# A change to a kernel

A Trainium2 kernel in raw Bass. Each change is traced through the code before it is run; then its result is given, and at the end why.

## The inputs

From the reference program:

~~~python
D_MODEL = 1024
BATCH = 1
SEQ = 256
DEPTH = 2
SSM_GROUPS = 32
SSM_GROUP_CH = 16
SSM_WIDTH = SSM_GROUPS * SSM_GROUP_CH
SSM_STATE = 64
DT_MIN = 0.001
DT_MAX = 0.1
N_HEADS = 8
HEAD_DIM = 64
ATTN_WIDTH = N_HEADS * HEAD_DIM
MOBA_BLOCK = 256
MOBA_TOPK = 3
Q_BLOCK = 128
ROPE_THETA = 10000.0
D_IN = SSM_WIDTH + 3 * ATTN_WIDTH + 2 * D_MODEL
N_GROUPS = 4
EXPERTS_PER_GROUP = 8
N_EXPERTS = N_GROUPS * EXPERTS_PER_GROUP
EXPERT_TOPK = 2
D_EXPERT = 512
EXPERT_ROWS = 256
NORM_EPS = 1e-6
kernel_name = "hybrid_s5_moba_hmoe_trunk"
~~~

The reference program's inputs, by name, type and shape:

~~~text
x: float32 [1, 256, 1024]
norm1_g: float32 [2, 1024]
w_in: float32 [2, 1024, 4096]
ssm_a_re: float32 [2, 32, 64]
ssm_a_im: float32 [2, 32, 64]
ssm_log_dt: float32 [2, 32]
ssm_b_re: float32 [2, 32, 64, 16]
ssm_b_im: float32 [2, 32, 64, 16]
ssm_c_re: float32 [2, 32, 16, 64]
ssm_c_im: float32 [2, 32, 16, 64]
ssm_d: float32 [2, 512]
w_glu: float32 [2, 512, 2048]
q_norm_g: float32 [2, 64]
k_norm_g: float32 [2, 64]
w_attn: float32 [2, 512, 1024]
w_out: float32 [2, 1024, 1024]
norm2_g: float32 [2, 1024]
router_w_group: float32 [2, 1024, 4]
router_b_group: float32 [2, 4]
router_w_expert: float32 [2, 1024, 32]
router_b_expert: float32 [2, 32]
w_gate_up: float32 [2, 32, 1024, 1024]
w_down: float32 [2, 32, 512, 1024]
~~~

## The kernel

This version passes the check below. Parts that the changes do not touch are left out, as marked.

~~~python
import math
from contextlib import ExitStack
import numpy as np
import concourse.bass as bass
from concourse import mybir
F32 = mybir.dt.float32
I32 = mybir.dt.int32
U32 = mybir.dt.uint32
ALU = mybir.AluOpType
ACT = mybir.ActivationFunctionType
AX = mybir.AxisListType
P = 128
DEPTH = 2
D = 1024
SEQ = 256
NT = SEQ // P
KC = D // P
# ... lines 18 to 23 left out
EXPERTS, EGROUPS, EPG = 32, 4, 8
FF = 512
SLOTS = 64
LANE = 32
TRIO = 3
UNITS = (EXPERTS + TRIO - 1) // TRIO
DUO = TRIO * (UNITS - 1)
UNIT_STEPS = 3 * UNITS
BRANCH = UNITS - 3
SLOT = 4096
RING = 9
OV_BLOCKS = 12
OV_PAIRS = OV_BLOCKS // 2
# ... lines 37 to 43 stand in the diff
ROUND15 = 1.5 * 2.0 ** 8
TWO_PI = 6.2831850
LOG2_E = 1.4426950408889634
LN2_HIGH = 0.693359375
# ... lines 48 to 62 left out
def constants():
# ... lines 64 to 81 left out
    put("lane", 1 + np.arange(P) % LANE + LANE * (np.arange(P) < LANE))
# ... lines 83 to 106 left out
def trunk(nc, x, norm1_g, w_in, ssm_a_re, ssm_a_im, ssm_log_dt, ssm_b_re, ssm_b_im, ssm_c_re, ssm_c_im,
# ... lines 108 to 110 left out
    def sb(name, cols, dt=F32):
        return ctx.enter_context(nc.sbuf_tensor(name, [P, cols], dt))[:]
    per, ahead = {}, {}
    def signal(name, times=1, start=0):
        sem = ctx.enter_context(nc.semaphore(name))
        per[sem.name], ahead[sem.name] = times, start
        return sem
    def at(sem, rnd, k):
        return rnd * per[sem.name] + k + ahead[sem.name]
    def counted(sem, rnd):
        return Counted(at(sem, rnd, 0), per[sem.name])
    ps = ctx.enter_context(nc.psum_tensor("ps", [P, 8, 512], F32))[:]
    xs = sb("xs", NT * D).rearrange("p (t d) -> p t d", t=NT)
# ... lines 124 to 177 left out
    def wide_slot(i):
        return slot_cols(i).rearrange("p (k n) -> p k n", n=D)
# ... lines 180 to 195 left out
    y1, y2, y3 = a_(128), a_(128), a_(128)
# ... lines 197 to 230 left out
    xT = xs.rearrange("p t (h c s) -> p t h c s", h=2, c=4)[:, :, 0]
    ybuf = xs.rearrange("p t (h n) -> p t h n", h=2)[:, :, 1]
    back = route_cols.rearrange("p (t s) -> p t s", t=NT)
    match = lent[:, 0:256]
    pick = match
    backT = lent[:, 256:512].rearrange("p (t s) -> p t s", t=NT)
    act_buf = rope_cols
    ffT = early.rearrange("p (c s) -> p c s", c=4)
    x_rows = hT_all.rearrange("p (t k q) -> p t k q", t=NT, k=KC)
    x_cols = xs.rearrange("p t (q k) -> p t k q", k=KC)
    act_rows = ffT
    a_ = region(7 * SLOT)
    ov_sel = a_(OV_BLOCKS * NJ).rearrange("p (b j) -> p b j", b=OV_BLOCKS)
    ov_tmp = a_(OV_BLOCKS * NJ).rearrange("p (b j) -> p b j", b=OV_BLOCKS)
# ... lines 245 to 258 stand in the diff
    unit_used = signal("unit_used", UNIT_STEPS, UNIT_STEPS)
    ov_used = signal("ov_used", 3 * OV_PAIRS, 1)
    stored = signal("stored", 64)
    act_order, std_ready, rstd_ready = signal("act_order"), signal("std_ready"), signal("rstd_ready", 2)
# ... lines 263 to 265 left out
    u_mm, uT_ready, k_mm = (signal(n) for n in ("u_mm", "uT_ready", "k_mm"))
# ... lines 267 to 275 left out
    bu_done, scanned, rotated, carried = signal("bu_done", 8), signal("scanned", 8), signal("rotated", 32), signal("carried", 4)
    saved, y_square = signal("saved", 4), signal("y_square", 16)
    y_done, y_ready, gelu_in, gelu_tanh, z_ready = (signal(n, 16 if n == "gelu_tanh" else 8) for n in ("y_done", "y_ready", "gelu_in", "gelu_tanh", "z_ready"))
    gate_mm, gate_out = signal("gate_mm", 6), signal("gate_out", 8)
# ... lines 280 to 286 stand in the diff
    f_ready, expanded = signal("f_ready"), signal("expanded", 4)
    bt_mm, ct_mm, b_ready, c_ready = signal("bt_mm"), signal("ct_mm"), signal("b_ready", 4), signal("c_ready", 3)
    logits_mm, group_max, group_exp, top_diff, top_exp = (signal(n, k) for n, k in (
# ... lines 290 to 292 left out
    spared = signal("spared", 2)
    x_rows_ready = signal("x_rows_ready", 2)
    first_rows, first_xT = signal("first_rows"), signal("first_xT")
# ... lines 296 to 315 stand in the diff
    wattn_d = w_attn.rearrange("l (k p) n -> l p k n", p=P)
    wglu_d = w_glu.rearrange("l (k p) n -> l p k n", p=P)
    wout_d = w_out.rearrange("l (k p) n -> l p k n", p=P)
    wgu_d = w_gate_up.rearrange("l e (p k) n -> (l e) p k n", p=P)
    wdn_d = w_down.rearrange("l e (p k) n -> (l e) p k n", p=P)
    U0, V0, GS, GA = 0, D, 2 * D, 3 * D
    def flat(ap):
        return ap.rearrange("o p c n -> (o p) c n")
    def expert_part(index, i):
        if i >= 2 * TRIO:
            return flat(wdn_d[bass.ds(index, 1)])
        return flat(wgu_d[bass.ds(index, 1), :, 4 * (i // TRIO):4 * (i // TRIO) + 4, :])
# ... lines 328 to 335 stand in the diff
            def load_rows(i, w, k, c):
                sp.dma_start(wide_slot(i), flat(w[one_layer, :, k:k + 4, c:c + D])).then_inc(landed[i], 16)
            def load_glu(i, k):
# ... lines 339 to 342 left out
            def load_expert(i, index):
                sp.dma_start(wide_slot(i), expert_part(index, i)).then_inc(landed[i], 16)
            def load_setup(dst, src):
                sp.dma_start(dst, src).then_inc(setup_in, 16)
# ... lines 347 to 354 stand in the diff
            for i in range(2):
                sp.dma_start(wide_slot(i)[:, :, 512:D], flat(win_d[one_layer, :, 4 * i:4 * i + 4, 512:D])).then_inc(landed[i], 16)
            for r, b in enumerate((ssm_b_re, ssm_b_im)):
                load_setup(b_raw[:, r], b[one_layer].rearrange("o (i g) s h -> (o g s) i h", g=2))
            for r, c in enumerate((ssm_c_re, ssm_c_im)):
                load_setup(c_raw[:, r], c[one_layer].rearrange("o (q g) h s -> (o g h) q s", q=QUADS))
            for w, g in enumerate((q_norm_g, k_norm_g)):
                load_setup(qk_gain[:, w], g[one_layer].to_broadcast([P, HD]))
            if l:
                sp.wait_ge(unit_used, at(unit_used, l, -1))
            load_rows(2, win_d, 0, V0)
            load_rows(3, win_d, 4, V0)
            if l:
                sp.wait_ge(x_sum, at(x_sum, l - 1, 4))
                sp.dma_start(lent, consts[:, 2 * P:6 * P]).then_inc(const_in, 16)
# ... lines 370 to 407 left out
            sp.dma_start(wide_slot(9), expert_part(l * EXPERTS + DUO, 0)).then_inc(landed[9], 16)
            sp.dma_start(wide_slot(10), expert_part(l * EXPERTS + DUO + 1, 0)).then_inc(landed[10], 16)
            def load_piece(i, index, a, b, sem):
                sp.dma_start(wide_slot(i)[:, a:b], expert_part(index, i)[:, a:b]).then_inc(sem, 16)
            duo, second = l * EXPERTS + DUO, l * EXPERTS + TRIO
            for n, (part, a, b) in enumerate(((0, 0, 1), (0, 1, 2), (0, 2, 4), (1, 0, 2), (1, 2, 4))):
                if n in (0, 1, 3):
                    sp.wait_ge(freed, at(freed, l, (1, 2, 0, 3)[n]))
                else:
                    sp.wait_ge(unit_used, at(unit_used, l, part + 1))
# ... lines 418 to 420 left out
            sp.wait_ge(unit_used, at(unit_used, l, 3))
# ... lines 422 to 424 left out
            sp.wait_ge(unit_used, at(unit_used, l, 4))
            sp.sem_inc(settled, 1)
            for part in (1, 2):
                sp.wait_ge(unit_used, at(unit_used, l, 4 + part))
# ... lines 429 to 431 left out
            def load_home(u, home):
                sp.dma_start(wide_slot(home), expert_part(l * EXPERTS + (u - 1) * TRIO, 0)).then_inc(landed[home], 16)
            def load_rest(u):
                first = l * EXPERTS + (u - 1) * TRIO
                for part in range(3):
                    sp.wait_ge(unit_used, at(unit_used, l, u * 3 + (part - 2)))
# ... lines 438 to 452 left out
            with sp.If(most > 0):
                sp.wait_ge(ov_listed, at(ov_listed, l, 1))
                sp.wait_ge(over["match"], at(over["match"], l, 1))
                sp.sem_inc(settled, 1)
                sp.wait_ge(unit_used, at(unit_used, l, 3 * BRANCH))
                sp.sem_inc(settled, 1)
                with sp.Fori(0, OV_PAIRS) as i:
                    sp.wait_ge(ov_used, at(ov_used, l, i * 3))
                    for e in range(2):
                        expert = sp.value_load(ov_ids[0:1, bass.ds(i * 2 + e, 1)], min_val=0, max_val=EXPERTS - 1)
                        for part in range(3):
                            slot = TRIO * part + e
                            sp.dma_start(wide_slot(slot or 9), expert_part(l * EXPERTS + expert, slot)).then_inc(ov_landed, 16)
                sp.wait_ge(ov_used, at(ov_used, l, 3 * OV_PAIRS))
# ... lines 467 to 471 left out
            load_home(UNITS - 2, 9)
            load_rest(UNITS - 2)
            last = l * EXPERTS + (UNITS - 2) * TRIO
            load_expert(0, last)
            sp.wait_ge(unit_used, at(unit_used, l, 3 * (UNITS - 2) + 1))
            sp.sem_inc(settled, 1)
            for e in (1, 2):
                load_expert(e, last + e)
# ... lines 480 to 510 stand in the diff
                    mm = pe.transpose(ps[:, k // 2, (k % 2) * SEQ + t * P:(k % 2) * SEQ + (t + 1) * P],
                                      xs[:, t, k * P:(k + 1) * P], const("ident"))
                if k % 2:
                    mm.then_inc(hT_mm, 1)
# ... lines 515 to 535 left out
            mm.then_inc(ct_mm, 1)
        pe.sem_inc(unit_used, ahead[unit_used.name])
        pe.sem_inc(ov_used, ahead[ov_used.name])
        pe.wait_ge(zeroed, 1)
# ... lines 540 to 552 stand in the diff
                    for c in range(4):
# ... lines 554 to 561 stand in the diff
                    mm = pe.matmul(ps[:, 6, t * P:(t + 1) * P], const("ones"), diag[:, t], start=True, stop=True)
                mm.then_inc(spread_mm, 1)
            def project_qk(which):
                if which == "q":
                    pe.wait_ge(hT_ready, at(hT_ready, l, KC))
                bank, slot, col = {"q": (0, 0, 512), "k": (2, 2, 0)}[which]
                for k in range(KC):
                    if k % 4 == 0:
                        weights(slot + k // 4, 0)
                    for t in range(NT):
                        mm = pe.matmul(ps[:, bank + t], hT[:, k, t * P:(t + 1) * P],
                                       wide_slot(slot + k // 4)[:, k % 4, col:col + 512], start=(k == 0), stop=(k == KC - 1))
                mm.then_inc(k_mm if which == "k" else front_used, 1)
            def project_v(t):
# ... lines 576 to 578 left out
                for k in range(KC):
                    mm = pe.matmul(ps[:, 6 + t], hT[:, k, t * P:(t + 1) * P], wide_slot(2 + k // 4)[:, k % 4, 512:D],
                                   start=(k == 0), stop=(k == KC - 1))
                if t == NT - 1:
                    mm.then_inc(front_used, 1)
            def scan_input(k):
# ... lines 585 to 592 left out
                for part in range(2):
                    for j in range(4):
                        r = slice(32 * j, 32 * j + 32)
# ... lines 596 to 726 left out
            def project_out(t, half, ks=range(KC)):
# ... lines 728 to 731 left out
                for k in ks:
                    if t == 0 and half == 0 and k % 4 == 0:
                        weights(9 + k // 4, 0)
                    mm = pe.matmul(ps[:, WO_BANK[t] + half], hT[:, k, t * P:(t + 1) * P],
                                   wide_slot(9 + k // 4)[:, k % 4, 512 * half:512 * half + 512], start=(k == 0), stop=(k == KC - 1))
                if KC - 1 in ks:
                    mm.then_inc(front_used if t and half else wo_done, 1)
            def project_last(part, ks):
                for k in ks:
                    c = 512 + 256 * part
                    mm = pe.matmul(ps[:, (7, 5)[part], 0:256], hT[:, k, P:2 * P], wide_slot(9 + k // 4)[:, k % 4, c:c + 256],
                                   start=(k == 0), stop=(k == KC - 1))
                if KC - 1 in ks:
                    mm.then_inc((wo_done, front_used)[part], 1)
            def turn_x(t, half, part=None):
                pe.wait_ge(x_mid, at(x_mid, l, 2 * t + half + 1 + (part or 0)))
                first = 4 * half + 2 * (part or 0)
                for c in range(first, first + (4 if part is None else 2)):
                    bank = 1 if t and c >= 6 else 2 * t + half
                    mm = pe.transpose(ps[:, bank, (c % 4) * P:(c % 4 + 1) * P], xs[:, t, c * P:(c + 1) * P], const("ident"))
                mm.then_inc(x_turned, 1)
            def route(t, half, part=None):
# ... lines 754 to 760 left out
                for k in range(first, first + (4 if part is None else 2)):
                    mm = pe.matmul(ps[:, LOGIT_BANK[t], 0:36], hT[:, k, t * P:(t + 1) * P], router_w[:, k],
                                   start=(k == 0), stop=(k == KC - 1))
                if half and part != 0:
                    mm.then_inc(logits_mm, 1)
            def positions(t):
                pe.wait_ge(assigned, at(assigned, l, t + 1))
                if t == 0 and l:
                    pe.wait_ge(const_in, at(const_in, l, 16))
                pe.matmul(ps[:, 1, 32 * t:32 * t + 32], const("upto"), assign[:, t], start=(t == 0), stop=False, skip_group_check=True)
                if t == 0:
                    pe.matmul(ps[:, 1, 32:96], const("ones"), wide(assign[:, 0], 1, [2, EXPERTS]), start=False, stop=False, skip_group_check=True)
                else:
                    pe.matmul(ps[:, 1, 64:96], const("ones"), assign[:, 1], start=False, stop=True, skip_group_check=True).then_inc(pos_mm, 1)
            def keep_x(t):
# ... lines 776 to 785 stand in the diff
            setup_inputs_matrix(l)
            project_v(0)
            setup_outputs_matrix(l)
            project_v(1)
            gate(0, range(0, 2))
            scan_input(0)
            gate(0, range(2, KC))
# ... lines 793 to 800 left out
            gate(6, range(4, KC))
# ... lines 802 to 833 left out
            pe.wait_ge(x_mid, at(x_mid, l, 2))
# ... lines 835 to 839 left out
            project_last(0, range(4, KC))
            route(1, 0)
            project_last(1, range(4, KC))
# ... lines 843 to 850 left out
            def gather(S, i, ks=range(KC)):
                if 0 in ks:
                    pe.wait_ge(S["match"], at(S["match"], l, i + 1))
                for k in ks:
# ... lines 855 to 863 left out
            def activations(S, i, last=False):
                if last:
# ... lines 866 to 869 left out
                mm.then_inc(S["ffT_mm"], 1)
                pe.wait_ge(S["back"], at(S["back"], l, i + 1))
                for t in range(NT):
                    mm = pe.transpose(ps[:, 1, t * P:(t + 1) * P], back[:, t], const("ident"))
                mm.then_inc(S["backT_mm"], 1)
# ... lines 875 to 889 stand in the diff
                        slot = TRIO * part + e
                        if slot == 1 and experts == 2:
                            pe.wait_ge(landed[10], at(landed[10], l, 16 * (front_loads[10] + 1)))
# ... lines 893 to 899 left out
                def tail(n):
                    pe.wait_ge(tail_in[n], at(tail_in[n], l, TRIO * 16))
                for h in range(2):
                    if first and h == 0:
                        pe.wait_ge(first_xT, at(first_xT, l, 1))
                    else:
                        pe.wait_ge(main["xT"], at(main["xT"], l, 2 * i + (h + 1)))
                    if h and last and l < DEPTH - 1:
                        setup_vectors(l + 1)
                    if not (h and last):
                        arrived(h)
                    for k in range(4 * h, 4 * h + 4):
                        if first and k == 2:
                            gather_first(range(4, KC), 2, main["gathered"])
                            pe.wait_ge(main["xT"], at(main["xT"], l, 1))
                        if last and k in (4, 6, 7):
                            tail((4, 6, 7).index(k))
                        for half in range(2):
                            for n in range(4):
                                r = slice(LANE * n, LANE * (n + 1))
                                mm = pe.matmul(ps[r, half], xT[:, k // 4, k % 4, r], lane_cols(n, TRIO * h, k % 4, half),
                                               start=(k == 0), stop=(k == KC - 1), skip_group_check=True)
                        if first and k in (0, 1, 5):
                            mm.then_inc(freed, 1)
                    mm.then_inc(unit_used, 1)
                if not last:
                    gather(main, i + 1)
                activations(main, i, last)
                if not last:
                    pe.wait_ge(main["xT"], at(main["xT"], l, 2 * i + 4))
                def down(c, half):
                    for n in range(4):
                        r = slice(LANE * n, LANE * (n + 1))
                        mm = pe.matmul(ps[r, 2 + half], ffT[:, c, r], lane_cols(n, 2 * TRIO, c, half),
# ... lines 934 to 956 stand in the diff
                    for half in range(2):
                        for e in range(2):
                            rows_e = slice(SLOTS * e, SLOTS * (e + 1))
                            mm = pe.matmul(ps[rows_e, half], xT[:, k // 4, k % 4, rows_e],
                                           wide_slot((TRIO * (k // 4) + e) or 9)[:, k % 4, 512 * half:512 * half + 512],
                                           start=(k == 0), stop=(k == KC - 1), skip_group_check=True)
# ... lines 963 to 967 left out
                for half in range(2):
                    for c in range(4):
                        for e in range(2):
                            rows_e = slice(SLOTS * e, SLOTS * (e + 1))
                            mm = pe.matmul(ps[rows_e, 2 + half], ffT[:, c, rows_e],
                                           wide_slot(2 * TRIO + e)[:, c, 512 * half:512 * half + 512],
                                           start=(c == 0), stop=(c == 3), skip_group_check=True)
                    mm.then_inc(ov_used if half else S["y0_mm"], 1)
                scatter(S, i)
            def trio_lanes(i, odd=False):
                spare = pe.value_load(spare_at[0:1, bass.ds(i, 1)], min_val=0, max_val=SLOT * (TRIO - 1))
                spare_0 = pe.value_load(spare9_at[0:1, bass.ds(i, 1)], min_val=0, max_val=SLOT * 9) if odd else spare
                def lane_cols(n, base, k, half):
                    if n > 0:
                        slot = 9 if odd and base + n == 1 else base + n - 1
                        return wide_slot(slot)[:, k, 512 * half:512 * half + 512]
                    return pool_all[:, bass.ds((spare if base else spare_0) + (SLOT * base + D * k + 512 * half), 512)]
                return lane_cols
            def duo_lanes(n, base, k, half):
                slot = base + n // 2
                home = 9 if slot == 0 else 10 if slot == 1 else slot
                return wide_slot(home)[:, k, 512 * half:512 * half + 512]
            def gather_first(ks, bank, sem):
                for k in ks:
# ... lines 992 to 996 left out
            pe.wait_ge(main["match"], at(main["match"], l, 1))
# ... lines 998 to 1011 left out
            with pe.If(most > 0):
# ... lines 1013 to 1017 left out
                pe.wait_ge(over["xT"], at(over["xT"], l, per[over["xT"].name]))
                pe.sem_inc(settled, 1)
            with pe.Else():
                for n in ("gathered", "ffT_mm", "backT_mm", "y0_mm"):
                    pe.sem_inc(over[n], per[over[n].name])
# ... lines 1023 to 1026 left out
            unit(UNITS - 1, TRIO, trio_lanes(UNITS - 2), last=True, turn=UNITS // 2)
            if l < DEPTH - 1:
                norm(l + 1)
    @block.scalar
    def _(act):
# ... lines 1032 to 1041 left out
        def norm_squares(n):
            for t in range(NT):
                act.activation(junk[:, t], xs[:, t], ACT.Square, accum_out=ssq[:, t:t + 1]).then_inc(act_order, 1)
                A.add()
            act.wait_ge(act_order, A.value())
            act.wait_ge(const_in, 16)
            act.activation(std, ssq, ACT.Sqrt, bias=const("eps"), scale=1.0 / D).then_inc(std_ready, 1)
# ... lines 1049 to 1058 left out
            act.activation(turn_b[:, h], turn_a[:, h], ACT.Sin, scale=TWO_PI / 2).then_inc(act_order, 1)
            act.wait_ge(act_order, A.next())
            act.activation(turn_b[:, h], turn_b[:, h], ACT.Square).then_inc(half_ready, 1)
            act.activation(sinT[:, 8 * h:8 * h + 8], turn_a[:, h], ACT.Sin, scale=TWO_PI).then_inc(stepped, 1)
# ... lines 1063 to 1069 stand in the diff
            setup_one(l)
            setup_steps(0)
            setup_steps(1)
            setup_sines(l, 0)
# ... lines 1074 to 1089 left out
            def save(k):
                act.wait_ge(scanned, at(scanned, l, k + 1))
                act.copy(edge[:, k], wst[:, :, :, HALF - 1]).then_inc(saved, 1)
            def square(k):
                act.wait_ge(y_ready, at(y_ready, l, k + 1))
                act.activation(y2, y1, ACT.Square, scale=math.sqrt(GELU_CUBE)).then_inc(y_square, 1)
# ... lines 1096 to 1110 left out
            def probs_turned(b):
                act.wait_ge(p_turned, at(p_turned, l, b + 1))
                for n in range(2):
                    act.copy(probs[:, n * 512:(n + 1) * 512], ps[:, (0, 2, 0)[b] + n]).then_inc(pT_ready, 1)
# ... lines 1115 to 1152 left out
            for n in range(2):
                act.copy(qT[:, 2 * n:2 * n + 2].rearrange("p c s -> p (c s)"), ps[:, n]).then_inc(qT_ready, 1)
            square(4)
            act.wait_ge(qk_turned, at(qk_turned, l, 2))
            for n in range(2):
                act.copy(kT[:, 2 * n:2 * n + 2].rearrange("p c s -> p (c s)"), ps[:, n]).then_inc(kT_ready, 1)
# ... lines 1159 to 1177 left out
            for t in range(NT):
                act.wait_ge(mixT_mm, at(mixT_mm, l, 2 * t + 1))
                act.copy(hT[:, 0:4, t * P:(t + 1) * P], ps[:, 2].rearrange("p (c s) -> p c s", c=4)).then_inc(mixT_act, 1)
            def x_square(t, half, a=0, b=512):
                c = slice(512 * (half > 0) + a, 512 * (half > 0) + b)
                act.activation(rope_cols[:, 0:b - a], xs[:, t, c], ACT.Square, accum_out=mid_ss[:, t, half:half + 1]).then_inc(act_order, 1)
# ... lines 1184 to 1188 left out
            for t in range(NT):
                act.wait_ge(x_mid, at(x_mid, l, 2 * t + 1))
                x_square(t, 0)
                act.activation(ssq[:, t:t + 1], mid_ss[:, t, 0:1], ACT.Identity, bias=const("eps"), scale=1.0 / D).then_inc(act_order, 1)
                biased = A.next()
                x_out(t, 0, 4)
                act.wait_ge(x_mid, at(x_mid, l, 2 * t + 2))
                act.wait_ge(act_order, biased)
                if t:
                    x_square(t, 1, 0, 256)
                    act.activation(ssq[:, t:t + 1], mid_ss[:, t, 1:2], ACT.Identity, bias=ssq[:, t:t + 1], scale=1.0 / D).then_inc(act_order, 1)
                    act.wait_ge(act_order, A.next())
                    x_out(t, 1, 2)
                    act.wait_ge(x_mid, at(x_mid, l, 5))
# ... lines 1203 to 1205 left out
                act.activation(std[:, t:t + 1], mid_ss[:, t, 1 + t:2 + t], ACT.Sqrt, bias=ssq[:, t:t + 1], scale=1.0 / D).then_inc(mid_std, 1)
# ... lines 1207 to 1216 left out
            if l < DEPTH - 1:
                load_rows(l + 1)
            def unit(S, i, gate_up_done):
                gate_up_done()
                act.activation(act_buf, ps[:, 0], ACT.Tanh, scale=0.5).then_inc(S["tanh"], 1)
                act.wait_ge(S["ffT_mm"], at(S["ffT_mm"], l, i + 1))
                act.copy(ffT.rearrange("p c s -> p (c s)"), ps[:, 0]).then_inc(S["ffT"], 1)
                act.wait_ge(S["y0_mm"], at(S["y0_mm"], l, i + 1))
                act.copy(ybuf[:, 0], ps[:, 2]).then_inc(S["y0"], 1)
            def main_unit(i):
                unit(main, i, lambda: act.wait_ge(unit_used, at(unit_used, l, i * 3 + 2)))
# ... lines 1228 to 1234 left out
            with act.If(most > 0):
                with act.Fori(0, OV_PAIRS) as i:
                    unit(over, i, lambda: act.wait_ge(ov_used, at(ov_used, l, i * 3 + 2)))
            with act.Else():
                for n in ("tanh", "ffT", "y0"):
                    act.sem_inc(over[n], per[over[n].name])
            act.nop()
# ... lines 1242 to 1253 stand in the diff
        def norm_scale(n):
            ve.wait_ge(std_ready, at(std_ready, n, 1))
            ve.reciprocal(rstd, std).then_inc(rstd_ready, 1)
            ve.wait_ge(rstd_ready, at(rstd_ready, n, 1))
# ... lines 1258 to 1260 left out
        def norm_turned(n, gain):
            for k in range(KC):
# ... lines 1263 to 1266 left out
        def angles(S, l, h):
            a, b = turn_a[:, h], turn_b[:, h]
            tiles = slice(8 * h, 8 * h + 8)
# ... lines 1270 to 1374 left out
        ve.wait_ge(const_in, 16)
        norm_scale(0)
        for l in range(DEPTH):
# ... lines 1378 to 1385 left out
            ve.wait_ge(u_mm, at(u_mm, l, 1))
# ... lines 1387 to 1514 left out
            def residual_last(part):
                if part:
                    ve.wait_ge(front_used, at(front_used, l, 7))
                else:
                    ve.wait_ge(wo_done, at(wo_done, l, 4))
                c = slice(512 + 256 * part, 768 + 256 * part)
                ve.scalar_tensor_tensor(xs[:, 1, c], ps[:, (7, 5)[part], 0:256], 0.5, xs[:, 1, c], ALU.mult, ALU.add).then_inc(x_mid, 1)
            def residual(t, half):
                ve.wait_ge(wo_done, at(wo_done, l, 2 * t + half + 1))
                c = slice(512 * half, 512 * half + 512)
                ve.scalar_tensor_tensor(xs[:, t, c], ps[:, WO_BANK[t] + half], 0.5, xs[:, t, c], ALU.mult, ALU.add).then_inc(x_mid, 1)
# ... lines 1526 to 1541 left out
            if l:
                ve.wait_ge(const_in, at(const_in, l, 16))
# ... lines 1544 to 1606 left out
            def build_pick(S, i, slots, n, later=False):
                index = const("lane") if n == 4 else wide(const("slot"), 1, [2, SLOTS])
                index = index.rearrange("p (e s) -> p e s", e=n) if n == 4 else index
# ... lines 1610 to 1618 left out
            def weigh(S, i, weights, n):
                ve.wait_ge(S["match"], at(S["match"], l, i + 1))
                ve.tensor_tensor(back.rearrange("p t (e s) -> p t e s", e=n), match.rearrange("p (t e s) -> p t e s", t=NT, e=n),
                                 wide(weights, 3, [NT, n, P // n]), ALU.mult).then_inc(S["back"], 1)
                ve.wait_ge(S["back"], at(S["back"], l, i + 1))
            def activate(S, i):
                ve.wait_ge(S["tanh"], at(S["tanh"], l, i + 1))
                ve.scalar_tensor_tensor(act_buf, act_buf, 1.0, ps[:, 0], ALU.add, ALU.mult).then_inc(S["silu"], 1)
                ve.wait_ge(S["silu"], at(S["silu"], l, i + 1))
                ve.tensor_tensor(act_rows.rearrange("p c q -> p q c"), act_buf.rearrange("p (q c) -> p q c", c=4),
                                 ps[:, 1].rearrange("p (q c) -> p q c", c=4), ALU.mult).then_inc(S["h"], 1)
            def leave_back(S, i):
                ve.wait_ge(S["backT_mm"], at(S["backT_mm"], l, i + 1))
                ve.tensor_copy(backT.rearrange("p t s -> p (t s)"), ps[:, 1, 0:NT * P]).then_inc(S["backT"], 1)
            def lanes(z, b):
                return z[:, :, bass.ds(b, 1)].rearrange("p t o n -> p t (o n)")
            def last_half(S, i):
                ve.tensor_copy(ybuf[:, 1], ps[:, 3]).then_inc(S["y1"], 1)
            trios = slice(0, TRIO * (UNITS - 1))
            duo = slice(TRIO * (UNITS - 1), EXPERTS)
            U = UNITS - 1
# ... lines 1640 to 1647 left out
            ve.tensor_reduce(trio_max[:, 0:U], by_unit(trio_tmp[:, trios]), AX.X, ALU.max).then_inc(dve_layer, 1)
            L.add()
            ve.wait_ge(dve_layer, L.next())
            ve.tensor_tensor(by_unit(chosen[:, trios]), by_unit(trio_tmp[:, trios]), wide(trio_max[:, 0:U], 2, [U, TRIO]), ALU.is_equal).then_inc(dve_layer, 1)
            ve.tensor_copy(lane_slot[:, :, 0:U, 1:4], slot_of[:, :, trios].rearrange("p t (b n) -> p t b n", n=TRIO)).then_inc(dve_layer, 1)
            L.add()
            ve.wait_ge(dve_layer, L.next())
            ve.tensor_tensor(spread_slots, slot_of[:, :, trios], wide(chosen[:, trios], 1, [NT, TRIO * U]), ALU.mult).then_inc(dve_layer, 1)
            ve.wait_ge(dve_layer, L.next())
            ve.tensor_reduce(lane_slot[:, :, 0:U, 0], spread_slots.rearrange("p t (b n) -> p t b n", n=TRIO), AX.X, ALU.add).then_inc(dve_layer, 1)
# ... lines 1658 to 1663 left out
            ve.tensor_reduce(trio_max[:, 0:U], by_unit(place), AX.X, ALU.add).then_inc(dve_layer, 1)
            ve.scalar_tensor_tensor(left, chosen, -float(LANE), count, ALU.mult, ALU.add).then_inc(dve_layer, 1)
            L.add()
            ve.wait_ge(dve_layer, L.next())
            ve.tensor_copy(spare_at[:, 0:U], trio_max[:, 0:U]).then_inc(spared, 1)
            ve.tensor_scalar(left, left, float(LANE), None, ALU.subtract).then_inc(dve_layer, 1)
            ve.wait_ge(dve_layer, L.next())
            ve.tensor_reduce(trio_max[:, U:U + 1], left, AX.X, ALU.max).then_inc(dve_layer, 1)
            ve.wait_ge(dve_layer, L.next())
            ve.tensor_scalar(ov_flag, trio_max[:, U:U + 1], 0.0, None, ALU.max).then_inc(routed, 1)
# ... lines 1674 to 1676 left out
            for ks, bank, done, left_sem in ((slice(0, 2), 2, at(first_rows, l, 1), first_xT), (slice(2, 4), 3, at(main["gathered"], l, 1), main["xT"])):
                ve.wait_ge(first_rows if bank == 2 else main["gathered"], done)
                ve.tensor_tensor(xT[:, 0, ks], ps[:, bank].rearrange("p (k s) -> p k s", k=4)[:, ks], wide(gain2[:, ks], 2, [2, P]),
                                 ALU.mult).then_inc(left_sem, 1)
            ve.wait_ge(main["gathered"], at(main["gathered"], l, 2))
            ve.tensor_tensor(xT[:, 1], ps[:, 2].rearrange("p (k s) -> p k s", k=4), wide(gain2[:, 4:8], 2, [4, P]), ALU.mult).then_inc(main["xT"], 1)
            ve.scalar_tensor_tensor(trio_tmp[:, 0:U], by_unit(chosen[:, trios])[:, :, 0], 9.0 * SLOT, trio_max[:, 0:U], ALU.mult, ALU.add).then_inc(dve_layer, 1)
            ve.wait_ge(dve_layer, L.next())
            ve.tensor_copy(spare9_at[:, 0:U], trio_tmp[:, 0:U]).then_inc(spared, 1)
            ve.wait_ge(spared, at(spared, l, 2))
            ve.tensor_copy(lane_slot[:, :, U, 0], slot_of[:, :, TRIO * U]).then_inc(dve_layer, 1)
            ve.tensor_copy(lane_slot[:, :, U, 1:3], slot_of[:, :, duo]).then_inc(dve_layer, 1)
            ve.tensor_scalar(lane_slot[:, :, U, 3], slot_of[:, :, TRIO * U + 1], float(LANE), None, ALU.subtract).then_inc(dve_layer, 1)
# ... lines 1690 to 1710 left out
            ve.tensor_copy(lane_weight[:, :, 0:U, 1:4], weight_of[:, :, trios].rearrange("p t (b n) -> p t b n", n=TRIO)).then_inc(dve_layer, 1)
            ve.tensor_copy(lane_weight[:, :, U, 0], weight_of[:, :, TRIO * U]).then_inc(dve_layer, 1)
            ve.tensor_copy(lane_weight[:, :, U, 1:3], weight_of[:, :, duo]).then_inc(dve_layer, 1)
            ve.tensor_copy(lane_weight[:, :, U, 3], weight_of[:, :, TRIO * U + 1]).then_inc(dve_layer, 1)
            ve.tensor_tensor(spread_slots, weight_of[:, :, trios], wide(chosen[:, trios], 1, [NT, TRIO * U]), ALU.mult).then_inc(dve_layer, 1)
# ... lines 1716 to 1718 left out
            ve.tensor_reduce(lane_weight[:, :, 0:U, 0], spread_slots.rearrange("p t (b n) -> p t b n", n=TRIO), AX.X, ALU.add).then_inc(dve_layer, 1)
# ... lines 1720 to 1725 left out
            ve.wait_ge(unit_used, at(unit_used, l, 3))
# ... lines 1727 to 1732 left out
            ve.wait_ge(unit_used, at(unit_used, l, 6))
            last_half(main, 1)
            def inner_unit(i):
# ... lines 1736 to 1740 left out
                ve.wait_ge(unit_used, at(unit_used, l, i * 3 + 3))
# ... lines 1742 to 1747 left out
            with ve.If(most > 0):
# ... lines 1749 to 1766 left out
                ve.tensor_scalar(served, chosen, float(LANE), float(LANE), ALU.mult, ALU.add).then_inc(dve_list, 1)
                ve.wait_ge(dve_list, Q.next())
                for t in range(NT):
# ... lines 1770 to 1778 left out
                    for r in range(EXTRA):
                        e = slice(r * EXPERTS, (r + 1) * EXPERTS)
# ... lines 1781 to 1787 left out
                build_pick(over, 0, ov_slot[:, :, 0:2], 2)
                leave_gather(over, 0)
                with ve.Fori(0, OV_PAIRS) as i:
                    weigh(over, i, blocks(ov_weight, i), 2)
                    build_pick(over, i + 1, blocks(ov_slot, i + 1), 2)
                    activate(over, i)
                    leave_gather(over, i + 1)
                    leave_back(over, i)
                    ve.wait_ge(ov_used, at(ov_used, l, i * 3 + 3))
                    last_half(over, i)
                build_pick(over, OV_PAIRS + 1, lane_slot[:, :, BRANCH - 1], 4, later=True)
                leave_gather(over, OV_PAIRS + 1)
                ve.wait_ge(over["match"], at(over["match"], l, per[over["match"].name]))
                ve.sem_inc(settled, 1)
            with ve.Else():
                for s in [dve_list, ov_listed] + [over[n] for n in ("match", "xT", "back", "silu", "h", "backT", "y1")]:
                    ve.sem_inc(s, per[s.name])
            ve.nop()
            inner_unit(BRANCH)
            inner_unit(BRANCH + 1)
            if l < DEPTH - 1:
                take_vectors(l + 1)
# ... lines 1810 to 1820 stand in the diff
                norm_scale(l + 1)
    @block.gpsimd
    def _(pool):
        def setup(n, S):
# ... lines 1825 to 1827 left out
            if n:
                pool.wait_ge(unit_used, at(unit_used, n, -1))
# ... lines 1830 to 1834 left out
            for v, (f, r) in enumerate(((f_re, 0), (f_im, 1), (f_re, 1), (f_im, 0))):
# ... lines 1836 to 1845 left out
        pool.wait_ge(const_in, 16)
        for l in range(DEPTH):
            L = counted(pool_layer, l)
            setup(l, L)
            if l:
                pool.wait_ge(main["h"], at(main["h"], l - 1, UNITS))
                pool.wait_ge(const_in, at(const_in, l, 16))
# ... lines 1853 to 1884 left out
            def gelu(k):
                half, q = divmod(k, 4)
                pool.wait_ge(y_square, at(y_square, l, 2 * (k + 1)))
                pool.tensor_tensor(y3, y2, y1, ALU.mult).then_inc(gelu_in, 1)
                pool.wait_ge(gelu_tanh, at(gelu_tanh, l, 2 * (k + 1)))
                pool.tensor_tensor(uT[:, q, half * HALF:(half + 1) * HALF], y2, y1, ALU.mult).then_inc(z_ready, 1)
# ... lines 1891 to 1916 left out
            pool.tensor_tensor(router_w, router_w, wide(turned("norm2"), 2, [KC, 36]), ALU.mult).then_inc(router_ready, 1)
# ... lines 1918 to 1940 left out
~~~

## The check

Each version is built for the chip and then run in the instruction-level simulator with its race detector on. The run must end, and the outputs must be finite and agree with the reference within bounds. A version can fail by a data race, a semaphore race, a deadlock, NaN or inf, wrong values, a read of memory that it has not written, or a refusal by the build. The simulator fills memory that was never written with NaN and refuses most reads of bytes that still belong to an earlier tile. The race detector takes semaphore waits and drains, with what follows from them, as order. Queue order serves between TensorE's matmuls and transposes, except in the row-tile case below; on another engine it does not order a compute instruction's write after an earlier compute instruction's read, whatever the distance. It also counts as data races, when nothing orders them, two engines on one PSUM bank and 32-partition quadrant, reads included; two matmuls from different row tiles of one tiling mode into one bank and quadrant; and two Pool instructions in which different Q7 cores both read or both write the same 16 partitions, the cores being counted from each operand's start partition. A wait on an engine's compute instruction covers its earlier compute instructions. Most reads of SBUF or PSUM bytes last written under another tensor's name are refused, padding included.

## Change 1, to the kernel above

~~~diff
--- before.py
+++ after.py
@@ -37,7 +37,7 @@
 EXTRA = SEQ // SLOTS
 NJ = EXTRA * EXPERTS
 FRONT_USES = 7
-WARM = 2
+WARM = 3
 EPS = 1e-6
 BIG = 3.0e38
 ROUND = 1.5 * 2.0 ** 23
@@ -245,14 +245,14 @@
     ov_on, ov_cum, ov_v = a_(NJ), a_(NJ), a_(NJ)
     ov_at = a_(OV_BLOCKS)
     zeroed = signal("zeroed")
-    const_in, x_in, x_rest = signal("const_in", 16), signal("x_in", 32), signal("x_rest", 16)
+    const_in, x_in = signal("const_in", 16), signal("x_in", 32)
     layer_in = signal("layer_in", 5 * 16)
     rows_in, setup_in, dt_in = signal("rows_in", 5 * 16), signal("setup_in", 6 * 16), signal("dt_in", 16)
     first_u = [signal(f"first_u{i}", 16) for i in range(2)]
     front_loads = [3, 3, 3, 2, 0, 0, 0, 0, 0, 1, 1]
     unit_loads = [UNITS // 2 + 3, UNITS + 1, UNITS + 1, UNITS, UNITS, UNITS - 1, UNITS - 1, UNITS - 1, UNITS - 2, UNITS // 2, 1]
     landed = [signal(f"landed{i}", 16 * (front_loads[i] + unit_loads[i])) for i in range(RING + 2)]
-    tail_in = [signal(f"tail_in{n}", TRIO * 16) for n in range(7)]
+    tail_in = [signal(f"tail_in{n}", TRIO * 16) for n in range(8)]
     freed = signal("freed", 3)
     ov_landed = signal("ov_landed", 16 * 6 * OV_PAIRS)
     front_used = signal("front_used", FRONT_USES)
@@ -280,7 +280,7 @@
     glu_mm, glu_tanh, glu_out = signal("glu_mm", 3), signal("glu_tanh", 4), signal("glu_out", 4)
     ya_mm, mixed = signal("ya_mm", 3), signal("mixed", 4)
     mixT_mm, mixT_act, mixT_dve = signal("mixT_mm", 4), signal("mixT_act", 2), signal("mixT_dve", 2)
-    wo_done, x_mid, x_sum, x_new = signal("wo_done", 4), signal("x_mid", 5), signal("x_sum", 4), [signal(f"x_new{t}", 2) for t in range(NT)]
+    wo_done, x_mid, x_sum, x_new = signal("wo_done", 4), signal("x_mid", 5), signal("x_sum", 6), [signal(f"x_new{t}", 3) for t in range(NT)]
     vec_mm, vec_ready = signal("vec_mm"), signal("vec_ready")
     turn_ready, one_ready, turns_ready = signal("turn_ready"), signal("one_ready", 2), signal("turns_ready", 2)
     stepped, half_ready = signal("stepped_or_sine", 2 * TILES + 2), signal("half_ready", 2)
@@ -296,20 +296,23 @@
     dve_layer, dve_list = signal("dve_layer", 187), signal("dve_list", 25)
     settled = signal("settled")
     pool_layer = signal("pool_layer", 31)
-    def pair_signals(prefix, pairs, gathers):
+    def pair_signals(prefix, pairs, gathers, parts):
         s = {}
         s["match"] = signal(prefix + "match", gathers)
         for n in ("gathered", "xT"):
             s[n] = signal(prefix + n, 2 * gathers)
-        for n in ("back", "tanh", "silu", "h", "ffT_mm", "backT_mm", "ffT", "backT", "y0_mm", "y0", "y1"):
+        for n in ("back", "tanh", "silu", "h", "ffT_mm", "backT_mm", "ffT", "backT", "y0"):
             s[n] = signal(prefix + n, pairs)
+        for n in ("y0_mm", "y1"):
+            s[n] = signal(prefix + n, pairs + parts)
         return s
-    main, over = pair_signals("m_", UNITS, UNITS), pair_signals("ov_", OV_PAIRS, OV_PAIRS + 2)
+    main, over = pair_signals("m_", UNITS, UNITS, 1), pair_signals("ov_", OV_PAIRS, OV_PAIRS + 2, 0)
     Y_BANK = (2, 2, 2, 2, 2, 2, 2, 7)
     GATE_BANK = (0, 1, 0, 1, 0, 3, 3, 3)
     GLU_BANK = (4, 6, 4, 6)
     WO_BANK = (4, 6)
     LOGIT_BANK = (4, 0)
+    X_PARTS = (slice(0, 512), slice(512, 768), slice(768, D))
     def wide(ap, axis, shape):
         return ap.unsqueeze(axis).to_broadcast([P] + list(shape))
     win_d = w_in.rearrange("l (k p) n -> l p k n", p=P)
@@ -328,8 +331,7 @@
     block = ctx.enter_context(nc.Block())
     @block.sync
     def _(sp):
-        x_d = x.rearrange("o (t p) d -> p (o t) d", p=P)
-        sp.dma_start(xs[:, :, 0:512], x_d[:, :, 0:512]).then_inc(x_in, 16)
+        sp.dma_start(xs, x.rearrange("o (t p) d -> p (o t) d", p=P)).then_inc(x_in, 16)
         sp.dma_start(const("ident"), consts[:, 0:P]).then_inc(x_in, 16)
         for l in range(DEPTH):
             one_layer = bass.ds(l, 1)
@@ -347,8 +349,6 @@
             if l:
                 sp.wait_ge(unit_used, at(unit_used, l, -2))
             for i in range(2):
-                if i and not l:
-                    sp.dma_start(xs[:, :, 512:D], x_d[:, :, 512:D]).then_inc(x_rest, 16)
                 sp.dma_start(wide_slot(i)[:, :, 0:512], flat(win_d[one_layer, :, 4 * i:4 * i + 4, 0:512])).then_inc(first_u[i], 16)
             if not l:
                 sp.dma_start(cst[:, P:], consts[:, P:]).then_inc(const_in, 16)
@@ -480,31 +480,24 @@
             for part in (1, 2):
                 sp.wait_ge(unit_used, at(unit_used, l, 3 * (UNITS - 2) + part + 1))
                 sp.sem_inc(settled, 1)
-                for n, (a, b) in enumerate(((0, 2), (2, 3), (3, 4))):
-                    if part == 2 and n == 2:
-                        break
+                for n, (a, b) in enumerate(((0, 2), (2, 3), (3, 4))) if part == 1 else ((3, (0, 2)),):
                     for e in range(TRIO):
-                        load_piece(TRIO * part + e, last + e, a, b, tail_in[3 * part - 3 + n])
-            for half in range(2):
-                c = slice(512 * half, 512 * half + 512)
+                        load_piece(TRIO * part + e, last + e, a, b, tail_in[n])
+            for n, a, b, c in ((4, 2, 4, X_PARTS[0]), (5, 2, 3, slice(512, D)), (6, 3, 4, X_PARTS[1]), (7, 3, 4, X_PARTS[2])):
                 for e in range(TRIO):
-                    i = 2 * TRIO + e
-                    sp.dma_start(wide_slot(i)[:, 3:4, c], expert_part(last + e, i)[:, 3:4, c]).then_inc(tail_in[5 + half], 16)
-        for half in range(2):
-            c = slice(512 * half, 512 * half + 512)
+                    sp.dma_start(wide_slot(2 * TRIO + e)[:, a:b, c], expert_part(last + e, 2 * TRIO + e)[:, a:b, c]).then_inc(tail_in[n], 16)
+        for n, c in enumerate(X_PARTS):
             for t in range(NT):
-                sp.wait_ge(x_new[t], at(x_new[t], DEPTH - 1, half + 1))
+                sp.wait_ge(x_new[t], at(x_new[t], DEPTH - 1, n + 1))
             sp.dma_start(out.rearrange("o (t p) d -> p (o t) d", p=P)[:, :, c], xs[:, :, c]).then_inc(stored, 16)
-        sp.wait_ge(stored, 16 * 2)
+        sp.wait_ge(stored, 16 * 3)
     @block.tensor
     def _(pe):
-        def norm(n, ks=range(KC)):
-            for k in ks:
-                if not n and k == 4:
-                    pe.wait_ge(x_rest, 16)
-                if n and k % 4 == 0:
+        def norm(n):
+            for k in range(KC):
+                if n and k in (0, 4, 6):
                     for t in range(NT):
-                        pe.wait_ge(x_new[t], at(x_new[t], n - 1, k // 4 + 1))
+                        pe.wait_ge(x_new[t], at(x_new[t], n - 1, (0, 4, 6).index(k) + 1))
                 if n and k == 0:
                     pe.wait_ge(vec_ready, at(vec_ready, n, 1))
                 for t in range(NT):
@@ -540,13 +533,13 @@
         for _ in range(WARM):
             pe.matmul(ps[:, 6], hT_all[:, 0:P], hT_all[:, P:P + 512], start=True, stop=True)
         pe.wait_ge(x_in, 32)
-        norm(0, range(0, 4))
+        norm(0)
         setup_vectors(0)
         for l in range(DEPTH):
             def weights(i, turn):
                 pe.wait_ge(landed[i], at(landed[i], l, 16 * (turn + 1)))
-            def project_u(ks):
-                for k in ks:
+            def project_u():
+                for k in range(KC):
                     pe.wait_ge(hT_ready, at(hT_ready, l, k + 1))
                     if k % 4 == 0:
                         pe.wait_ge(first_u[k // 4], at(first_u[k // 4], l, 16))
@@ -554,8 +547,7 @@
                         mm = pe.matmul(ps[:, 4 + c // 2, (c % 2) * SEQ:(c % 2 + 1) * SEQ],
                                        wide_slot(k // 4)[:, k % 4, c * P:(c + 1) * P], hT[:, k],
                                        start=(k == 0 and c % 2 == 0), stop=(k == KC - 1), skip_group_check=True)
-                if KC - 1 in ks:
-                    mm.then_inc(u_mm, 1)
+                mm.then_inc(u_mm, 1)
             def spread_rms():
                 pe.wait_ge(diag_ready, at(diag_ready, l, 2))
                 for t in range(NT):
@@ -776,10 +768,7 @@
                 for half in range(2):
                     pe.matmul(ps[:, 4 + 2 * t + half], const("ident"), xs[:, t, 512 * half:512 * half + 512],
                               start=True, stop=False, skip_group_check=True)
-            project_u(range(0, 4))
-            if not l:
-                norm(0, range(4, KC))
-            project_u(range(4, KC))
+            project_u()
             spread_rms()
             project_qk("q")
             project_qk("k")
@@ -875,15 +864,17 @@
                 if last:
                     keep_busy(1)
                 pe.wait_ge(S["ffT"], at(S["ffT"], l, i + 1))
-            def scatter(S, i, last=False):
+            def scatter(S, i):
                 pe.wait_ge(S["backT"], at(S["backT"], l, i + 1))
                 for half in range(2):
                     pe.wait_ge(S[("y0", "y1")[half]], at(S[("y0", "y1")[half]], l, i + 1))
                     for t in range(NT):
-                        mm = pe.matmul(ps[:, 4 + 2 * t + half], backT[:, t], ybuf[:, half],
-                                       start=False, stop=False, skip_group_check=True)
-                        if last:
-                            mm.then_inc(x_sum, 1)
+                        pe.matmul(ps[:, 4 + 2 * t + half], backT[:, t], ybuf[:, half],
+                                  start=False, stop=False, skip_group_check=True)
+            def scatter_part(n, t):
+                a, b = (0, 0, 256)[n], (512, 256, 512)[n]
+                pe.matmul(ps[:, 4 + 2 * t + (n > 0), a:b], backT[:, t], ybuf[:, int(n > 0), a:b],
+                          start=False, stop=False, skip_group_check=True).then_inc(x_sum, 1)
             def unit(i, experts, lane_cols, first=False, last=False, turn=0, odd=False):
                 def arrived(part):
                     for e in range(experts):
@@ -934,23 +925,45 @@
                                        start=(c == 0), stop=(c == 3), skip_group_check=True)
                     if c == 3:
                         mm.then_inc(unit_used if half else main["y0_mm"], 1)
+                def down_part(c, part):
+                    cols = slice(256 * part - 256, 256 * part)
+                    for n in range(4):
+                        r = slice(LANE * n, LANE * (n + 1))
+                        mm = pe.matmul(ps[r, (3, 0)[part - 1], 0:256], ffT[:, c, r], lane_cols(n, 2 * TRIO, c, 1)[:, cols],
+                                       start=(c == 0), stop=(c == 3), skip_group_check=True)
+                    if c == 3:
+                        mm.then_inc((main["y0_mm"], unit_used)[part - 1], 1)
                 if last:
                     if l < DEPTH - 1:
                         pe.wait_ge(vec_ready, at(vec_ready, l + 1, 1))
-                    for c in range(3):
-                        if c != 1:
-                            tail(3 + c // 2)
-                        for half in range(2):
-                            down(c, half)
-                    for half in range(2):
-                        tail(5 + half)
-                        down(3, half)
+                    tail(3)
+                    for c in range(2):
+                        down(c, 0)
+                        for part in (1, 2):
+                            down_part(c, part)
+                    tail(4)
+                    for c in (2, 3):
+                        down(c, 0)
+                    tail(5)
+                    for part in (1, 2):
+                        down_part(2, part)
+                    pe.wait_ge(main["backT"], at(main["backT"], l, i + 1))
+                    pe.wait_ge(main["y0"], at(main["y0"], l, i + 1))
+                    scatter_part(0, 0)
+                    for part in (1, 2):
+                        tail(5 + part)
+                        down_part(3, part)
+                    scatter_part(0, 1)
+                    for part in (1, 2):
+                        pe.wait_ge(main["y1"], at(main["y1"], l, i + part))
+                        for t in range(NT):
+                            scatter_part(part, t)
                 else:
                     arrived(2)
                     for half in range(2):
                         for c in range(4):
                             down(c, half)
-                scatter(main, i, last)
+                    scatter(main, i)
             def pair(S, i):
                 pe.wait_ge(S["xT"], at(S["xT"], l, 2 * i + 2))
                 for k in range(KC):
@@ -1063,7 +1076,6 @@
         A = Counted(0, 0)
         load_rows(0)
         act.wait_ge(x_in, 32)
-        act.wait_ge(x_rest, 16)
         norm_squares(0)
         for l in range(DEPTH):
             act.dma_start(gain2, norm2_g[bass.ds(l, 1)].rearrange("o (p k) -> (o p) k", k=KC)).then_inc(layer_in, 16)
@@ -1242,12 +1254,12 @@
             main_unit(BRANCH)
             main_unit(BRANCH + 1)
             main_unit(UNITS - 1)
-            for half in range(2):
-                act.wait_ge(x_sum, at(x_sum, l, 2 * half + 1))
-                act.copy(xs[:, 0, 512 * half:512 * half + 512], ps[:, 4 + half]).then_inc(x_new[0], 1)
+            for n, c in enumerate(X_PARTS):
+                act.wait_ge(x_sum, at(x_sum, l, 2 * n + 1))
+                act.copy(xs[:, 0, c], ps[:, 4:6].rearrange("p b n -> p (b n)")[:, c]).then_inc(x_new[0], 1)
             if l < DEPTH - 1:
                 for t in range(NT):
-                    act.wait_ge(x_new[t], at(x_new[t], l, 2))
+                    act.wait_ge(x_new[t], at(x_new[t], l, 3))
                 norm_squares(l + 1)
     @block.vector
     def _(ve):
@@ -1810,11 +1822,13 @@
             weigh(main, U, lane_weight[:, :, U - 1], 4)
             activate(main, U)
             leave_back(main, U)
+            ve.wait_ge(main["y0_mm"], at(main["y0_mm"], l, UNITS + 1))
+            ve.tensor_copy(ybuf[:, 1, 0:256], ps[:, 3, 0:256]).then_inc(main["y1"], 1)
             ve.wait_ge(unit_used, at(unit_used, l, U * 3 + 3))
-            last_half(main, U)
-            for half in range(2):
-                ve.wait_ge(x_sum, at(x_sum, l, 2 * half + 2))
-                ve.tensor_copy(xs[:, 1, 512 * half:512 * half + 512], ps[:, 6 + half]).then_inc(x_new[1], 1)
+            ve.tensor_copy(ybuf[:, 1, 256:512], ps[:, 0, 0:256]).then_inc(main["y1"], 1)
+            for n, c in enumerate(X_PARTS):
+                ve.wait_ge(x_sum, at(x_sum, l, 2 * n + 2))
+                ve.tensor_copy(xs[:, 1, c], ps[:, 6:8].rearrange("p b n -> p (b n)")[:, c]).then_inc(x_new[1], 1)
             L.close()
             if l < DEPTH - 1:
                 norm_turned(l + 1, turned("norm1"))
~~~

### Trace

1. The hunks in order.
- `WARM` 2→3: one more dummy matmul into bank 6.
- `x_rest` goes. `tail_in` grows to 8.
- `x_sum` goes from 4 to 6 per layer, and each `x_new[t]` from 2 to 3.
- `pair_signals` gains `parts`: main `y0_mm` and `y1` become UNITS + 1 per layer, over's are unchanged.
- `X_PARTS` is 0:512, 512:768, 768:1024.
- SP: one load of `xs`, new tail pieces, three output stores.
- PE: `norm` and `project_u` are no longer split. `norm` waits at k = 0, 4, 6.
- PE: `scatter` loses `last`. `scatter_part` and `down_part` are new, the latter using banks 3 and 0. The last unit is reordered.
- ACT: the `x_rest` wait goes, and three copies from banks 4 and 5 go to `xs[:, 0]`.
- DVE: two part copies into `ybuf[:, 1]`, then three copies from banks 6 and 7 to `xs[:, 1]`.

2. Input side. Is `x_in` still complete at 32? The whole-`xs` DMA gives 16 and the identity 16. PE and ACT both wait `x_in` 32. With `x_rest` removed, both printed waits on it and its increment are removed too. `norm(0)` now transposes all of `xs` behind that one wait. The third warm matmul repeats the operands of the other two on the same engine, behind `zeroed`.

3. Tail loads. For part 1 the enumerate gives n = 0, 1, 2, with three DMAs each, so 48 = TRIO * 16 on `tail_in[0..2]`. For part 2 the tuple gives n = 3, rows 0:2. The second loop gives n = 4 (rows 2:4, columns 0:512), n = 5 (row 2, columns 512:1024), n = 6 (row 3, 512:768) and n = 7 (row 3, 768:1024). The uses: `tail(3)` precedes c = 0, 1. `tail(4)` precedes `down(2, 0)` and `down(3, 0)`. `tail(5)` precedes `down_part(2, ..)`. `tail(5 + part)` is 6 or 7 before `down_part(3, part)`, whose columns 0:256 or 256:512 of the right half match. Every piece is waited for.

4. Counts. UNITS = 11, so the last unit has i = 10. `down(3, 0)` raises `y0_mm` to 11, which ACT awaits with `at(.., i + 1)`. `down_part(3, 1)` raises it to 12, which DVE awaits with `UNITS + 1`. `down_part(3, 2)` gives the last `unit_used`, 33 within the layer, and DVE awaits `U * 3 + 3` = 33. DVE raises `y1` to 11 and 12, and PE waits `i + part` = 11, 12. The per-layer totals of 12 agree, and over with parts 0 keeps its totals. No cycle appears: DVE's first copy needs only bank 3's four chunks, and PE reaches `down_part(3, 2)` without waiting for DVE.

5. Is bank 0 free for `down_part(.., 2)`? ACT's ffT copy reads `ps[:, 0]`, and PE waits `S["ffT"]` at the end of `activations`. DVE's reads in `activate` precede `S["h"]`; the transposes that consume h stand in left-out lines, but the ffT they produce follows them. Bank 3 is copied by DVE after `y0_mm` 12, when PE has finished its four chunks there; PE then writes bank 0 and bank 6. Bank 0 is copied only after `unit_used` 33. These closures hold.

6. SBUF aliases: `ybuf[:, half]` is `xs[:, half, 512:1024]`. DVE's copy n = 1 overwrites `ybuf[:, 1, 0:256]` after `x_sum` 4, when both readers `scatter_part(1, 0)` and `(1, 1)` are done. Copy n = 2 waits for 6. ACT writes over `ybuf[:, 0]` after `x_sum` 3, and its readers are increments 1 and 2. These are ordered.

7. Do the final copies out of PSUM keep clear of PE? The x_sum sequence is: 1 `scatter_part(0,0)` bank 4; 2 `(0,1)` bank 6; 3 `(1,0)` bank 5, columns 0:256; 4 `(1,1)` bank 7, columns 0:256; 5 `(2,0)` bank 5, columns 256:512; 6 `(2,1)` bank 7, columns 256:512.
ACT at n = 1 waits `at(x_sum, l, 3)` and reads bank 5 columns 0:256, all four quadrants. PE's instruction 5 writes bank 5. Before it PE waits only `main["y1"]` at 12, which DVE raises from `ybuf[:, 1, 256:512]` without regard to ACT. No wait on `x_new` lies between. So ACT's read and PE's write of one bank and quadrant are unordered.
The Trainium skill's PSUM page makes this a collision by bank and quadrant even at disjoint columns, and says the hardware does not arbitrate.

8. The same for bank 7: DVE at n = 1 waits `x_sum` 4 and reads bank 7 columns 0:256, while PE's instruction 6 writes bank 7 columns 256:512. DVE signals `y1` = 12 before this copy, so that wait orders nothing after it. A second unordered pair.
In the old code each half was a full bank, whose copy began after its only remaining write. Splitting a bank in two created the overlap.

9. Other waits on `x_sum`. SP in layer 1 has `sp.wait_ge(x_sum, at(x_sum, l - 1, 4))` and then `sp.dma_start(lent, consts[:, 2 * P:6 * P])`. The threshold is 0 * 6 + 4 = 4, formerly the full count, now four of six. `backT` is `lent[:, 256:512]`, and increments 5 and 6 come from matmuls reading `backT[:, 0]` and `backT[:, 1]`. SP's earlier printed waits, `unit_used` at −2 and −1, give at most 65 of 66, all before the scatters end. Nothing printed orders this DMA write after those reads: a third race, which could also feed constants to the last scatter in place of `backT`.

10. The remaining places. The output stores wait `x_new` n + 1 for both t, and `stored` reaches 48 = 16 * 3. `norm(1)` waits 1, 2, 3 at k = 0, 4, 6, matching columns 0:512, 512:768 and 768:1024. `norm_squares` waits for 3. The flattened `ps[:, 4:6]` view sliced by `X_PARTS` stays in one bank per copy, and fp32 reads are legal for ACT and DVE.

11. Weighing. Counts, loads and operands hold, so a hang or a refusal is unlikely. The unordered bank 5 pair in layer 0 is met first and rests on no timing, since no semaphore chain links ACT's copy to `scatter_part(2, 0)`. The bank 7 pair and the stale `x_sum` threshold of 4 over `lent` follow. Wrong values are possible from the last one, but the race detector should report first. The forecast is a data race.

Verdict before the run: it fails with a data race (chance of passing: 3 in 100).

### Result

The version failed with a data race.

~~~text
PsumBankConflict: PSUM bank conflict (core 0): Activation READ(ps) and the earlier PE WRITE(ps) both use PSUM bank 5, partitions 0-31, and nothing orders them: the earlier instruction is PE instruction #1964 and engine Activation is only synchronized with PE instructions through #1962.
Prior Instruction I-3821 :  PE Matmult wait:S[m_y1]>=12 out=[dt.float32@ps_set+2816:[[4096, 128], [1, 256]]] in=[dt.float32@xs_set+1792:[[2048, 128], [1, 256]], dt.float32@cst_set+512:[[1240, 128], [1, 128]]] start_tensor_calc=False stop_tensor_calc=False tile_size=(128, 128) tile_position=(0, 0)  update:S[x_sum]++1
Current Instruction I-7107 : ACT TensorCopy wait:S[x_sum]>=3 out=[dt.float32@xs_set+512:[[2048, 128], [1, 256]]] in=[dt.float32@ps_set+2560:[[4096, 128], [1, 256]]]  update:S[x_new0]++1
~~~

## Trying a fix

Steps 7 and 8 found this fault. PE #1964, `wait:S[m_y1]>=12`, is `scatter_part(2, 0)`, writing bank 5 columns 256:512. ACT's `S[x_sum]>=3` copy, synchronized through #1962, reads columns 0:256. Bank 7 matches. Holding part 2 for the copies preserves early evacuation. Step 9's SP threshold needs six.

~~~diff
--- before.py
+++ after.py
@@ -366,5 +366,5 @@
             load_rows(3, win_d, 4, V0)
             if l:
-                sp.wait_ge(x_sum, at(x_sum, l - 1, 4))
+                sp.wait_ge(x_sum, at(x_sum, l - 1, 6))
                 sp.dma_start(lent, consts[:, 2 * P:6 * P]).then_inc(const_in, 16)
             load_layer(router_w[:, :, 0:4], router_w_group[one_layer].rearrange("o (k p) n -> (o p) k n", p=P))
@@ -958,4 +958,6 @@
                         pe.wait_ge(main["y1"], at(main["y1"], l, i + part))
                         for t in range(NT):
+                            if part == 2:
+                                pe.wait_ge(x_new[t], at(x_new[t], l, 2))
                             scatter_part(part, t)
                 else:
~~~

Each `x_new[t]` reaches 2 only after the middle-column copy, so PE's last write to bank 5 or 7 follows that read. Those copies need only `x_sum` 3 and 4, and DVE has already raised `y1` to 12, so no cycle arises. SP's DMA over `lent` now follows all six reads of `backT`. No total changes. The remaining risk is a left-out wait that still uses an old `x_sum` or `x_new` count, or a hidden race; passing is likely. Chance of passing: 84 in 100.

The patched version passed the check.

The pass confirms that the added waits on `x_new[t]` at 2 close the bank 5 fault in the simulator; the patched version was not run on a chip. They cure it. Each part-2 scatter gives up its overlap with the middle-column copy of its bank, and `scatter_part(2, 1)`, which stands behind the wait on `x_new[0]` in PE's queue, also follows ACT's copy out of bank 5. The part copies and three stores stay. The bank 7 wait and the SP threshold of 6 were not tested alone.

## Why change 1 failed

The deciding rule, in the message and on the Trainium skill's PSUM page, is that two engines may not touch one bank and quadrant unordered, disjoint columns included. In the kernel before the change, one scatter per bank raised `x_sum` before each whole-bank copy, so no write to that bank was still due.

A chip could be harmed: the PSUM page measures `PSUM_COLLISION` with wrong reads when such accesses coincide. No chip run is shown.

The trace in hindsight. The forecast of a data race was right, and step 7 decided it. One detail of step 4 is false as written: PE does not reach `down_part(3, 2)` without waiting for DVE, because `pe.wait_ge(main["backT"], ...)` stands before `scatter_part(0, 0)` and DVE raises `backT` in `leave_back`. DVE does that before its wait on `y0_mm`, so step 4's conclusion that there is no cycle still holds.

Step 8's bank 7 pair and step 9's threshold of 4 out of 6 before the `lent` load are not named by the message. Both follow from the printed lines, but no run showed either. The patched version orders both: `x_new[1]` at 2 precedes `scatter_part(2, 1)`, and the `lent` load waits for the sixth `x_sum` increment. Step 5 leaned in part on left-out lines for the transposes that consume h. The pass supports the simulator side of the new tail pieces, the `down_part` banks and the `y0_mm` and `y1` counts.

To carry over. When a copy out of a PSUM bank is split so that part of it starts early, check whether another engine still has an access due in that bank and quadrant, a read or a write and even at other columns, that nothing orders against the copy. When a semaphore's count per layer changes, recheck every fixed threshold on it, such as `at(x_sum, l - 1, 4)`.
